# A change to a kernel

A Trainium2 kernel in raw Bass. Each change is traced through the code before it is run; then its result is given, and at the end why.

## The inputs

From the reference program:

~~~python
D_MODEL = 1024
BATCH = 1
SEQ = 128
DEPTH = 2
DEC_BATCH = 1
DEC_SEQ = 512
PAST_LEN = 128
GRID_W = 64
EPS = 1e-6
N_EVEN = (DEPTH + 1) // 2
N_ODD = DEPTH // 2
HG_DK = 128
HG_DV = 128
HG_HEADS = (D_MODEL // 2) // HG_DV
HG_CHUNK = 64
HEAD_DIM = 64
N_HEADS = (D_MODEL // 2) // HEAD_DIM
KV_HEADS = 2
Q_PER_KV = N_HEADS // KV_HEADS
WINDOW = 128
ATT_BLOCK = 128
ROPE_BASE = 10000.0
NEG_INF = -1e30
EVEN_IN = 3 * HG_HEADS * HG_DK + 2 * HG_HEADS * HG_DV + N_HEADS * HEAD_DIM + 2 * KV_HEADS * HEAD_DIM
EVEN_OUT = HG_HEADS * HG_DV + N_HEADS * HEAD_DIM
D_RNN = D_MODEL
RG_BLOCKS = 4
RG_BW = D_RNN // RG_BLOCKS
CONV_W = 4
RG_C = 8.0
PEER_HEADS = 8
PEER_NK = 128
PEER_EXPERTS = PEER_NK * PEER_NK
PEER_DK = 256
PEER_TOPK = 16
PEER_BLOCK = 128
kernel_name = 'hybrid_diffusion_prefix_step'
~~~

The reference program's inputs, by name, type and shape:

~~~text
x_prompt: float32 [1, 128, 1024]
x_sample: float32 [1, 512, 1024]
cache_k: float32 [1, 1, 128, 2, 64]
cache_v: float32 [1, 1, 128, 2, 64]
state_hgrn_fwd: float32 [1, 1, 4, 128, 128]
state_hgrn_bwd: float32 [1, 1, 4, 128, 128]
state_lru_fwd: float32 [1, 1, 1024]
state_lru_bwd: float32 [1, 1, 1024]
c: float32 [1, 1024]
c_ctx: float32 [1024]
norm1_g: float32 [2, 1024]
norm2_g: float32 [2, 1024]
w_mod: float32 [2, 1024, 6144]
b_mod: float32 [2, 6144]
w_in_even: float32 [1, 1024, 3328]
w_out_even: float32 [1, 1024, 1024]
hgrn_lb_fwd: float32 [2, 512]
hgrn_lb_bwd: float32 [2, 512]
hgrn_gnorm_g: float32 [1, 512]
attn_sink: float32 [1, 8]
w_in_odd: float32 [1, 1024, 2048]
w_out_odd: float32 [1, 1024, 1024]
conv_w: float32 [1, 4, 1024]
conv_b: float32 [1, 1024]
rg_w_a: float32 [1, 2, 4, 256, 256]
rg_b_a: float32 [1, 2, 1024]
rg_w_x: float32 [1, 2, 4, 256, 256]
rg_b_x: float32 [1, 2, 1024]
rg_lambda: float32 [1, 2, 1024]
peer_w_q: float32 [2, 1024, 2048]
peer_keys: float32 [2, 2, 8, 128, 128]
peer_u: float32 [2, 16384, 1024]
peer_v: float32 [2, 16384, 1024]
final_g: float32 [1024]
~~~

## The kernel

This version passes the check below. Parts that the changes do not touch are left out, as marked.

~~~python
from contextlib import ExitStack
import numpy as np
import concourse.bass as bass
from concourse import mybir
F32 = mybir.dt.float32
U32 = mybir.dt.uint32
ALU = mybir.AluOpType
ACT = mybir.ActivationFunctionType
AX = mybir.AxisListType
PHASES = ("mod", "even", "peer0", "odd", "peer1")
P = 128
D = 1024
KD = D // P
LP, LS = 128, 512
T = LP + LS
NB = T // P
SB = LS // P
# ... lines 18 to 21 left out
SLOTS = 10
NDIAG = 4
PER_HEAD = NB * TOPK
GROUP = 2
HG, CH = 4, 64
NCH = T // CH
SCH = LS // CH
NG, HD = 4, 64
SCALE = HD ** -0.5
RB = 4
# ... lines 32 to 37 left out
    def __init__(self, eng, sem, base=0, apart=False):
        self.eng, self.sem, self.base, self.n, self.apart = eng, sem, base, 0, apart
# ... lines 40 to 48 left out
def phase(nc, name, body):
    with ExitStack() as ctx:
        def sb(what, shape, dt=F32):
            return ctx.enter_context(nc.sbuf_tensor(f"{name}_{what}", shape, dt))
        def ps(what, cols):
            return ctx.enter_context(nc.psum_tensor(f"{name}_{what}", [P, cols], F32))
        used = []
        def sem(what):
            used.append(ctx.enter_context(nc.semaphore(f"{name}_{what}")))
            return used[-1]
# ... lines 59 to 68 left out
def norm_parts(sb, sem, pre, X, H, HT, ident, AB, ab_landed, ab_target, junk, tp):
# ... lines 70 to 75 left out
    def act(eng, x_ready=None):
# ... lines 77 to 86 left out
        for b in range(NB):
            eng.wait_ge(turned, b + 1)
            eng.activation(HT[:, :, b * P:(b + 1) * P], tp[b % 2][:, :].rearrange("p (k t) -> p k t", k=KD),
# ... lines 90 to 110 left out
def modulation(nc, X, ident, io):
    NCK = LAYERS * 6 * D // 512
    def body(sb, ps, sem):
# ... lines 114 to 125 left out
        with nc.Block() as block:
            @block.sync
            def _(sp):
                with sp.Fori(0, NCK // 2) as i:
                    for s in range(2):
                        sp.wait_ge(chunk_done, i * 2 + s + 1)
                        sp.dma_start(w[:, s, :], io["w_mod"][bass.ds(i * 2 + s, 1), :, :].rearrange("a p n -> (a p) n"))\
# ... lines 133 to 156 left out
            def _(dve):
# ... lines 158 to 161 left out
                with dve.Fori(0, NCK // 2) as i:
                    for s in range(2):
                        dve.wait_ge(chunk_done, i * 2 + s + 3)
                        dve.tensor_tensor(rows[:, bass.ds(i * 1024 + s * 512, 512)], out[s][0:2, :],
                                          bias[:, bass.ds(i * 1024 + s * 512, 512)], ALU.add).then_inc(chunk_read, 1)
# ... lines 167 to 173 left out
            def _(pe):
                pe.sem_inc(chunk_done, 2)
                pe.wait_ge(silu_done, 1)
                with pe.Fori(0, NCK // 2) as i:
# ... lines 178 to 185 left out
def load_mod(eng, io, dst, layer, section, landed):
    for c in range(2):
        lo = c * LAYERS * 6 * D + layer * 6 * D + section * D
        eng.dma_start(dst[:, c, :], broadcast_rows(io["mod_rows"], lo, D)).then_inc(landed, 16)
def project_and_peer(nc, X, H, HT, ident, iota16, layer, io):
    def body(sb, ps, sem):
# ... lines 192 to 234 left out
        landed = [sem(pre + f"landed{i}") for i in range(SLOTS)]
# ... lines 236 to 246 left out
        def heads(eng, body_of_head):
            with eng.Fori(0, HEADS - 1) as h:
# ... lines 249 to 252 left out
        with nc.Block() as block:
            @block.sync
            def _(sp):
# ... lines 256 to 265 left out
                with sp.Fori(0, HEADS - 1) as h:
                    sp.wait_ge(q_done, h * 2 + 2)
                    sp.dma_start(wq[:, :, :].rearrange("p k n -> p (k n)"),
                                 w_q[bass.ds(h + (layer * HEADS + 1), 1), :, :].rearrange("a p n -> (a p) n")).then_inc(wq_in, 16)
                    sp.wait_ge(sc_done, h * NB + NB)
                    sp.dma_start(keys[:, :, :].rearrange("p a n -> p (a n)"),
                                 kT[bass.ds(h + (layer * HEADS + 1), 1), :, :].rearrange("a p n -> (a p) n")).then_inc(keys_in, 16)
                sp.wait_ge(g2_in, 32)
            @block.gpsimd
            def _(pool):
                pool.wait_ge(h_ready, NB)
                def head(h, last):
                    for j in range(PER_HEAD):
                        if j % TOPK == 0:
                            pool.wait_ge(index_ready, h * NB + (j // TOPK + 1))
                        wait_apart(pool, slot_free, h * PER_HEAD + (j + 1))
                        pool.indirect_dma_start(ring[:, j % SLOTS, :], None, uv[:, :],
                                                bass.IndirectOffsetOnAxis(ap=index[:, j:j + 1], axis=0),
                                                element_offset=layer * EXPERTS * 2 * D)\
                            .then_inc(landed[j % SLOTS], 16)
                heads(pool, head)
            @block.scalar
            def _(act):
                def store_turned(b):
                    act.wait_ge(turned, b + 1)
                    act.activation(HT[:, :, b * P:(b + 1) * P], qp[:, :].rearrange("p (k t) -> p k t", k=KD),
# ... lines 292 to 324 left out
                def head(h, last):
                    for g in range(PER_HEAD // GROUP):
                        b, s = divmod(g, TOPK // GROUP)
                        act.wait_ge(dot_done, h * PER_HEAD + GROUP * (g + 1))
                        act.activation(acts[:, GROUP * g:GROUP * (g + 1)], dots[:, GROUP * g:GROUP * (g + 1)],
                                       ACT.Gelu_apprx_tanh).then_inc(act_done, 1)
                        if s == 2 and next_unit(b, last) is not None:
                            exponent(h * NB + (b + 1))
                        if not last and g == 14:
                            store_q(h + 1, 0)
                        if not last and g == 26:
                            store_q(h + 1, 1)
                        if not last and g == 28:
                            act.wait_ge(sc_done, h * NB + NB)
                            hand_q(h + 1)
                heads(act, head)
            @block.vector
            def _(dve):
# ... lines 343 to 429 left out
                def dot(h, j):
                    dve.wait_ge(landed[j % SLOTS], (h * (PER_HEAD // SLOTS) + (j // SLOTS + 1)) * 16)
# ... lines 432 to 445 left out
                def head(h, last):
                    r = None
                    for g in range(PER_HEAD // GROUP):
                        b, s = divmod(g, TOPK // GROUP)
                        for j in range(GROUP * g, GROUP * (g + 1)):
                            dot(h, j)
                        if g:
                            weight(h, g - 1)
                        nb = next_unit(b, last)
                        unit = h * NB + (b + 1)
                        if nb is not None:
                            if s == 0:
                                r = route_a(unit)
                            if s == 1:
                                route_b(r)
                            if s == 2:
                                route_c(r, nb)
                            if s == 3:
                                route_d(r, unit, nb)
                        if s == 3 and b:
                            add_unit(h, b - 1)
                    weight(h, PER_HEAD // GROUP - 1)
                    add_unit(h, NB - 1)
                heads(dve, head)
            @block.tensor
            def _(pe):
                pe.sem_inc(slot_free, SLOTS)
                def project(b):
                    if b >= 2:
                        pe.wait_ge(gated, b - 1)
                    for k in range(KD):
                        if b == 0 and k % 2 == 0:
                            pe.wait_ge(w_in[k // 2], 16)
                        for lo in (0, 512):
                            last = pe.matmul(acc[b % 2][:, lo:lo + 512], H[:, b, k * P:(k + 1) * P],
                                             w_out[:, k, lo:lo + 512], start=(k == 0), stop=(k == KD - 1))
                    last.then_inc(projected, 1)
# ... lines 483 to 489 left out
                def first_query(b):
# ... lines 491 to 495 left out
                    for a in range(2):
                        for k in range(KD):
                            last = pe.matmul(q0[:, a * P:(a + 1) * P], wq[:, k, a * P:(a + 1) * P],
                                             HT[:, k, b * P:(b + 1) * P], start=(k == 0), stop=(k == KD - 1))
                    last.then_inc(q0_done, 1)
                def query(h, n):
# ... lines 502 to 506 left out
                    for lo, hi in ((0, LS), (LS, T)):
                        last = pe.matmul(qp[:, lo:hi], wq[:, k, half * P:(half + 1) * P], HT[:, k, lo:hi],
# ... lines 509 to 519 left out
                    for a in range(2):
                        last = pe.matmul(sc[:, a * NK:(a + 1) * NK], qT[:, a, b * P:(b + 1) * P], keys[:, a, :],
                                         start=True, stop=True)
                    last.then_inc(sc_done, 1)
                for b in range(NB):
                    project(b)
                    if b >= 1:
                        turn(b - 1)
                    if b >= 2:
                        first_query(b - 2)
                    if b == 2:
                        scores(0, 0, None)
                turn(NB - 1)
                first_query(NB - 2)
                first_query(NB - 1)
                pe.wait_ge(q0_done, NB)
                pe.sem_inc(q_done, 2)
                def head(h, last):
                    for b in range(NB):
                        nb = next_unit(b, last)
                        if nb is not None:
                            scores(h + 1 if nb == 0 else h, nb, h * NB + (b + 1))
                        pe.wait_ge(added, h * NB + (1 if b == 0 else b))
                        for e in range(TOPK):
                            j = b * TOPK + e
                            pe.wait_ge(diag_done, h * PER_HEAD + (j + 1))
                            for lo in (0, 512):
                                last_mm = pe.matmul(acc[b % 2][:, lo:lo + 512], diag[:, j % NDIAG, :],
                                                    ring[:, j % SLOTS, D + lo:D + lo + 512],
                                                    start=(e == 0), stop=(e == TOPK - 1))
                            last_mm.then_inc(slot_free, 1)
                            if not last and j % 3 == 2 and j // 3 < 2 * KD:
                                query(h + 1, j // 3)
                heads(pe, head)
# ... lines 554 to 560 stand in the diff
        lb = sb("lb", [P, 2, HG])
        oml = sb("oml", [P, 2, HG])
        gn = sb("gn", [P, HG])
        reset = sb("reset", [P, T])
        tri = sb("tri", [P, 2, P])
        AB = sb("ABe", [P, 2, 2, D])
        work = lambda n: sb(n, [P, T])
        Q, SQ = work("Q"), work("SQ")
        V = sb("V", [P, NB, P])
        Vm = sb("Vm", [P, NB, 2, P])
        ZG = sb("ZG", [P, NB, P])
        ON = sb("ON", [P, NB, P])
        K = [work("Kf"), work("Kb")]
        G = [work("Gf"), work("Gb")]
        B = [work("Bf"), work("Bb")]
        QI = [work("QIf"), work("QIb")]
        KI = [work("KIf"), work("KIb")]
        QB = [work("QBf"), work("QBb")]
        KL = [work("KLf"), work("KLb")]
        KLT = [work("KLTf"), work("KLTb")]
        AT = [work("ATf"), work("ATb")]
        EBL = sb("EBL", [P, 2, NCH])
        S = [sb("Sf", [P, NCH + 1, P]), sb("Sb", [P, NCH + 1, P])]
        SS = sb("SS", [P, NB])
        RT = sb("RT", [P, NB])
        RS = sb("RS", [P, NB])
        D0, D1, D2, D3 = (ps(f"D{i}", 1024) for i in range(4))
        mod_in, lb_in, gn_in, watt_in = sem("e_mod_in"), sem("lb_in"), sem("gn_in"), sem("watt_in")
# ... lines 589 to 595 stand in the diff
        kl_done, klt_psum, klt_done = sem("kl_done"), sem("klt_psum"), sem("klt_done")
        at_psum, at_done, u_done, s_done = sem("at_psum"), sem("at_done"), sem("u_done"), sem("s_done")
        o_done, o_sq, ss_done, rt_done = sem("o_done"), sem("o_sq"), sem("ss_done"), sem("rt_done")
        on_done, on_turned, head_done, dstep = sem("on_done"), sem("on_turned"), sem("head_done"), sem("dstep")
        states_done = sem("states_done")
        st_free = sem("st_free")
        DSTEPS = 31
        NCONST = 12
        first = [0, CH - 1]
        final = [CH - 1, 0]
        middle = [CH // 2 - 1, CH // 2]
        def by_chunk(t):
            return t[:, :].rearrange("p (c t) -> p c t", t=CH)
        def at_step(t, i):
            return by_chunk(t)[:, :, i:i + 1].broadcast_to([P, NCH, CH])
        with nc.Block() as block:
            @block.sync
            def _(sp):
                load_mod(sp, io, AB[:, 0, :, :], 0, 1, mod_in)
                load_mod(sp, io, AB[:, 1, :, :], 0, 0, mod_in)
# ... lines 616 to 633 stand in the diff
            @block.gpsimd
            def _(pool):
                c = Count(pool, consts)
                c.add(pool.memset(reset[:, :], 1.0))
                c.add(pool.memset(tri[:, :, :], 1.0))
                c.add(pool.memset(Vm[:, :, :, :], 0.0))
                for d in range(2):
                    c.add(pool.memset(AT[d][:, :], 0.0))
                    c.add(pool.memset(S[d][:, SCH + d * (NCH - SCH - 1), :], 0.0))
                c.wait()
                c.add(pool.memset(by_chunk(reset)[:, :, 0:1], 0.0))
                c.add(pool.affine_select(out=tri[:, 0, :], in_=tri[:, 0, :], compare_op=ALU.is_ge, fill=0.0,
                                         base=0, pattern=[[1, P]], channel_multiplier=-1))
                c.add(pool.affine_select(out=tri[:, 1, :], in_=tri[:, 1, :], compare_op=ALU.is_ge, fill=0.0,
                                         base=0, pattern=[[-1, P]], channel_multiplier=1))
                c.wait()
                c.add(pool.affine_select(out=tri[:, 0, CH:P], in_=tri[:, 0, CH:P], compare_op=ALU.is_ge, fill=0.0,
                                         base=-CH, pattern=[[0, CH]], channel_multiplier=1))
                c.add(pool.affine_select(out=tri[:, 1, 0:CH], in_=tri[:, 1, 0:CH], compare_op=ALU.is_ge, fill=0.0,
                                         base=CH - 1, pattern=[[0, CH]], channel_multiplier=-1))
                assert c.n == NCONST
                with pool.Fori(0, HG) as h:
                    pool.wait_ge(v_done, h * 2 + 2)
                    wait_apart(pool, u_done, h * 2 + 1)
                    for half in range(2):
                        rows = slice(half * CH, half * CH + CH)
                        pool.tensor_copy(Vm[rows, :, half, :], V[rows, :, :]).then_inc(vm_done, 1)
            @block.scalar
            def _(act):
                act.wait_ge(lb_step, 2)
                act.activation(lbe[:, :, :, :], lbe[:, :, :, :], ACT.Exp).then_inc(lb_exp, 1)
                n_act(act)
                act.wait_ge(lb_ready, 1)
                with act.Fori(0, HG) as h:
                    act.wait_ge(head_done, h + 1)
                    for d, (src, p) in enumerate(((D0, proj[0]), (D1, proj[1]))):
# ... lines 670 to 672 left out
                    act.wait_ge(proj[2], h + 1)
                    act.activation(SQ[:, :], D0[:, 0:T], ACT.Sigmoid).then_inc(sig_done, 1)
                    act.wait_ge(sig_done, h * 3 + 3)
                    for d in range(2):
                        act.activation(G[d][:, :], G[d][:, :], ACT.Ln, scale=oml[:, d, bass.ds(h, 1)],
                                       bias=lb[:, d, bass.ds(h, 1)]).then_inc(ln_done, 1)
# ... lines 679 to 684 left out
                    act.wait_ge(proj[3], h + 2)
                    vg = D1[:, :].rearrange("p (b n) -> p b n", n=2 * P)
                    act.activation(V[:, 0:SB, :], vg[:, :, 0:P], ACT.Copy).then_inc(v_done, 1)
                    act.activation(V[:, SB, :], D0[:, T:T + P], ACT.Copy).then_inc(v_done, 1)
                    act.activation(ZG[:, 0:SB, :], vg[:, :, P:2 * P], ACT.Sigmoid)
                    act.activation(ZG[:, SB, :], D0[:, T + P:T + 2 * P], ACT.Sigmoid).then_inc(zg_sig, 1)
# ... lines 691 to 698 left out
            def _(dve):
                dve.sem_inc(head_done, 1)
# ... lines 701 to 704 left out
                c.add(dve.tensor_tensor(lbe[:, :, :, :], lbr[:, :, :, :],
                                        lbx[:, :, :].unsqueeze(2).broadcast_to([P, 2, 2, HG]), ALU.subtract))
# ... lines 707 to 718 left out
                with dve.Fori(0, HG) as h:
                    r = Count(dve, dstep, h * DSTEPS)
                    for d in range(2):
                        dve.wait_ge(sig_done, h * 3 + (d + 1))
                        r.add(dve.tensor_scalar(K[d][:, :], K[d][:, :], oml[:, d, bass.ds(h, 1)], None, ALU.mult))
                    dve.wait_ge(sig_done, h * 3 + 3)
                    dve.tensor_tensor(Q[:, :], D0[:, 0:T], SQ[:, :], ALU.mult).then_inc(q_made, 1)
                    for d in range(2):
                        dve.wait_ge(ln_done, h * 2 + (d + 1))
                        step = slice(None, None, -1) if d else slice(None)
# ... lines 729 to 745 left out
                    vg = D1[:, :].rearrange("p (b n) -> p b n", n=2 * P)
                    dve.tensor_tensor(ZG[:, 0:SB, :], ZG[:, 0:SB, :], vg[:, :, P:2 * P], ALU.mult).then_inc(vg_read, 1)
                    dve.tensor_tensor(ZG[:, SB, :], ZG[:, SB, :], D0[:, T + P:T + 2 * P], ALU.mult).then_inc(vg_read, 1)
# ... lines 749 to 753 left out
                    dve.wait_ge(s0_in, h * 32 + 32)
                    dve.wait_ge(st_free, h + 1)
                    def advance(d, src, dst, chunk):
                        if chunk < SCH:
                            U = (D0, D1)[d][:, chunk * P:(chunk + 1) * P]
                        else:
                            U = (D2, D3)[d][:, T + (chunk - SCH) * P:T + (chunk - SCH + 1) * P]
                        return dve.scalar_tensor_tensor(out=S[d][:, dst, :], in0=S[d][:, src, :],
                                                        scalar=EBL[:, d, chunk:chunk + 1], in1=U,
                                                        op0=ALU.mult, op1=ALU.add)
                    dve.wait_ge(u_done, h * 2 + 3)
                    for i in range(SCH - 1):
                        r.add(advance(0, i, i + 1, i))
                        r.add(advance(1, SCH - 1 - i, SCH - 2 - i, SCH - 1 - i))
                        if i < 1:
                            r.add(advance(0, SCH, SCH + 1, SCH))
                            r.add(advance(1, NCH - 1, SCH, NCH - 1))
                        if i == 1:
                            advance(0, SCH + 1, NCH, NCH - 1).then_inc(s_done, 1)
                            advance(1, SCH, NCH, SCH).then_inc(s_done, 1)
                        if i < SCH - 2:
                            r.wait()
                    r.wait()
                    dve.sem_inc(states_done, 1)
                    dve.wait_ge(o_sq, h + 1)
                    r.add(dve.tensor_reduce(SS[:, :], ON[:, :, :], AX.X, ALU.add))
                    r.wait()
                    dve.tensor_scalar(SS[:, :], SS[:, :], 1.0 / P, EPS, ALU.mult, ALU.add).then_inc(ss_done, 1)
                    dve.wait_ge(rt_done, h + 1)
                    r.add(dve.reciprocal(RS[:, :], RT[:, :]))
                    r.wait()
                    r.add(dve.tensor_tensor(ON[:, :, :], D2[:, 0:T].rearrange("p (b v) -> p b v", v=P),
                                            RS[:, :].unsqueeze(2).broadcast_to([P, NB, P]), ALU.mult))
                    r.wait()
                    dve.tensor_tensor(ON[:, :, :], ON[:, :, :], ZG[:, :, :], ALU.mult).then_inc(on_done, 1)
                    dve.wait_ge(on_turned, h + 1)
                    dve.tensor_scalar(YT[:, :, bass.ds(h * P, P)], D3[:, 0:T].rearrange("p (b t) -> p b t", t=P),
                                      gn[:, bass.ds(h, 1)], None, ALU.mult).then_inc(head_done, 1)
                    assert r.n == DSTEPS, r.n
            @block.tensor
            def _(pe):
                pe.sem_inc(proj[3], 1)
                pe.sem_inc(u_done, 1)
# ... lines 797 to 824 stand in the diff
                            last = pe.transpose(dst[:, b * P:(b + 1) * P], KL[d][:, b * P:(b + 1) * P], ident[:, :])
                        last.then_inc(klt_psum, 1)
                    for d, dst in enumerate((D2, D3)):
                        pe.wait_ge(klt_done, h * 2 + (d + 1))
                        for b in range(NB):
                            t = slice(b * P, (b + 1) * P)
                            last = pe.matmul(dst[:, t], KI[d][:, t], QI[d][:, t], start=True, stop=True)
                        last.then_inc(at_psum, 1)
                    pe.wait_ge(vm_done, h * 2 + 2)
                    pe.wait_ge(q_made, h + 1)
                    pe.wait_ge(vg_read, h * 2 + 2)
                    for d, (dst, extra) in enumerate(((D0, D2), (D1, D3))):
                        for b in range(NB):
                            out = dst[:, b * 2 * P:(b + 1) * 2 * P] if b < SB else extra[:, T:T + 2 * P]
                            if b == SB:
                                pe.wait_ge(at_done, h * 2 + (d + 1))
                            last = pe.matmul(out, KLT[d][:, b * P:(b + 1) * P],
# ... lines 842 to 853 stand in the diff
                                last = pe.matmul(D2[half * CH:(half + 1) * CH, t], QB[d][:, c * CH:(c + 1) * CH],
# ... lines 855 to 864 stand in the diff
        ROT = (2 * NG + 2) * HD
        cos = sb("cos", [P, SB, HD])
        sin = sb("sin", [P, SB, HD])
        QK = sb("QK", [P, NB, ROT])
        TR = sb("TR", [P, 2, ROT])
        VA = sb("VA", [P, NB, P])
        QT = sb("QT", [P, NG + 1, T])
        KT = QT[:, NG, :]
        QG = sb("QG", [P, T])
        CK = sb("CK", [P, P])
        CKT = sb("CKT", [P, P])
        CV = sb("CV", [P, P])
        band = sb("band", [P, 4, P])
        sink = sb("sink", [P, 2, NG])
        LG = sb("LG", [P, 2, 4 * P])
        PR = sb("PR", [P, 2, 4 * P])
        PT = sb("PT", [P, 2, 4 * P])
        mx = sb("mx", [P, 2 * NB])
        nm = sb("nm", [P, 2 * NB])
        den = sb("den", [P, 2 * NB])
        es = sb("es", [P, 2 * NB])
        rd = sb("rd", [P, 2 * NB])
        A = [ps(f"A{i}", 1024) for i in range(4)]
        L = [A[0][:, 0:512], A[0][:, 512:1024]]
        TP = [A[1][:, 0:512], A[1][:, 512:1024]]
        O = A[2]
        tables_in, ctx_in, sink_in, kv_out = sem("tables_in"), sem("ctx_in"), sem("sink_in"), sem("kv_out")
        mask_step, projected, evacuated = sem("mask_step"), sem("projected"), sem("evacuated")
        turned, t_stored, raw_k = sem("a_turned"), sem("a_stored"), sem("raw_k")
        rot_step, v_stored = sem("rot_step"), sem("v_stored")
        g_staged, lg_done, nm_done, exp_done = sem("g_staged"), sem("lg_done"), sem("nm_done"), sem("a_exp")
        pn_done, tp_done, pt_done, pv_done, o_stored = (sem(n) for n in ("pn_done", "tp_done", "pt_done", "pv_done", "o_stored"))
        astep = sem("astep")
        U = 2 * NB
        def spans(b):
# ... lines 900 to 904 left out
            hi = min(b + 2, SB)
            out.append((2, KT[:, b * P:hi * P]))
# ... lines 907 to 915 left out
        with nc.Block() as block:
# ... lines 917 to 938 left out
            def _(act):
# ... lines 940 to 951 left out
                with act.Fori(0, NG) as g:
                    act.wait_ge(pv_done, g * U + 1)
                    act.activation(QG[:, :], QT[:, bass.ds(g, 1), :].rearrange("p a t -> p (a t)"), ACT.Copy).then_inc(g_staged, 1)
                    for s in range(U + 1):
                        if s < U:
                            b, kv = divmod(s, 2)
                            lo, hi = columns(b)
                            c = slice(lo * P, hi * P)
# ... lines 960 to 962 left out
                            act.activation(es[:, s:s + 1], sink[:, kv, bass.ds(g, 1)], ACT.Exp,
                                           bias=nm[:, s:s + 1]).then_inc(exp_done, 1)
                        if s >= 1:
                            lo, hi = columns((s - 1) // 2)
                            c = slice(lo * P, hi * P)
# ... lines 968 to 970 left out
                    act.activation(YT[:, :, bass.ds(g * P + HG * P, P)],
                                   O[:, 0:T].rearrange("p (b t) -> p b t", t=P), ACT.Copy).then_inc(o_stored, 1)
            @block.vector
            def _(dve):
                dve.wait_ge(tables_in, 32)
                r = Count(dve, rot_step)
                for b in range(SB):
# ... lines 978 to 980 left out
                    head = lambda t: t.rearrange("p (n d) -> p n d", d=HD)
                    quarter = lambda t: t.rearrange("p (n a w f) -> p n a w f", a=2, w=2, f=HD // 4)
                    table = lambda t: t[:, b, :].unsqueeze(1).broadcast_to([P, n, HD])
                    r.add(dve.tensor_tensor(head(TR[:, 0, :]), head(z), table(cos), ALU.mult))
# ... lines 985 to 994 left out
                with dve.Fori(0, NG) as g:
                    r = Count(dve, astep, g * (3 * U))
                    for s in range(U + 1):
                        if s < U:
                            b, kv = divmod(s, 2)
                            lo, hi = columns(b)
                            c = slice(lo * P, hi * P)
# ... lines 1002 to 1006 left out
                            dve.tensor_scalar(nm[:, s:s + 1], mx[:, s:s + 1], sink[:, kv, bass.ds(g, 1)], -1.0,
                                              ALU.max, ALU.mult).then_inc(nm_done, 1)
                        if s >= 1:
                            q = s - 1
                            lo, hi = columns(q // 2)
                            c = slice(lo * P, hi * P)
# ... lines 1013 to 1021 left out
            def _(pe):
                for b in range(NB):
# ... lines 1024 to 1026 left out
                    for lo, hi in ((0, 512), (512, ROT + P)):
                        for k in range(KD):
                            last = pe.matmul(A[b % 2][:, lo:hi], HT[:, k, b * P:(b + 1) * P], watt[:, k, lo:hi],
# ... lines 1030 to 1047 left out
                with pe.Fori(0, NG) as g:
                    pe.wait_ge(g_staged, g + 1)
                    def logits(s):
                        b, kv = divmod(s, 2)
                        rows = slice(kv * HD, (kv + 1) * HD)
# ... lines 1053 to 1061 left out
                    for s in range(1, U + 2):
# ... lines 1063 to 1070 left out
                        if s >= 2:
# ... lines 1072 to 1076 left out
                            lo, hi = columns(b)
                            for n in range(lo, hi):
                                last = pe.matmul(O[kv * HD:(kv + 1) * HD, b * P:(b + 1) * P],
                                                 values(b, n)[:, kv * HD:(kv + 1) * HD], PT[:, q % 2, n * P:(n + 1) * P],
                                                 start=(n == lo), stop=(n == hi - 1))
                            last.then_inc(pv_done, 1)
    phase(nc, "att", body)
def even_mixer(nc, X, HT, YT, ident, io):
    with ExitStack() as ctx:
        watt = ctx.enter_context(nc.sbuf_tensor("watt", [P, KD, 6 * P], F32))
        hgrn(nc, X, HT, YT, watt, ident, io)
        attention(nc, X, HT, YT, watt, ident, io)
def rglru(nc, X, HT, YT, ident, io):
    def body(sb, ps, sem):
# ... lines 1091 to 1110 left out
        R, I, AA, HH = ([[sb(f"{n}{d}{c}", [P, T]) for c in range(W)] for d in range(2)] for n in ("R", "I", "AA", "HH"))
        Dp = [ps(f"D{i}", 1024) for i in range(4)]
        mod_in, chan_in = sem("l_mod_in"), sem("chan_in")
        n_act, n_dve, n_pe, h_stored, n_stored = norm_parts(sb, sem, "l_", X, YT, HT, ident, AB, mod_in, 64, Dp[2][:, :], Dp[0:2])
# ... lines 1115 to 1121 left out
        with nc.Block() as block:
            @block.sync
            def _(sp):
# ... lines 1125 to 1127 left out
                with sp.Fori(0, RB) as n:
                    sp.wait_ge(gt_done, n * W + 1)
                    sp.dma_start(w[:, :, :].rearrange("p k n -> p (k n)"),
                                 io["w_lru"][bass.ds(n, 1), :, :].rearrange("a p n -> (a p) n")).then_inc(w_in, 16)
                    sp.wait_ge(rg_done, n * (4 * W) + 1)
                    sp.dma_start(wrg[:, :, :, :].rearrange("p k m n -> p (k m n)"),
                                 io["w_rg"][bass.ds(n, 1), :, :].rearrange("a p n -> (a p) n")).then_inc(wrg_in, 16)
# ... lines 1135 to 1139 left out
            def _(pool):
                for c in range(W):
                    for lo, hi in ((0, 2), (LS + 2, LS + 5), (XP - 1, XP)):
                        pool.memset(xp[c][:, lo:hi], 0.0).then_inc(pads, 1)
            @block.scalar
            def _(act):
# ... lines 1146 to 1148 left out
                with act.Fori(0, RB) as n:
                    for c in range(W):
                        act.wait_ge(xr_done, n * W + (c + 1))
                        act.activation(xp[c][:, 2:LS + 2], Dp[c][:, 0:LS], ACT.Copy)
                        act.activation(xp[c][:, LS + 5:XP - 1], Dp[c][:, LS:T], ACT.Copy).then_inc(xp_done, 1)
# ... lines 1154 to 1159 left out
                    for d in range(2):
                        for c in range(W):
                            for dst, bias in ((R, BA), (I, BX)):
                                act.wait_ge(rg_done, n * (4 * W) + (i + 2))
                                act.activation(dst[d][c][:, :], Dp[i % 4][:, 0:T], ACT.Sigmoid,
# ... lines 1165 to 1179 left out
            def _(dve):
# ... lines 1181 to 1214 left out
                with dve.Fori(0, RB) as n:
                    r = Count(dve, lstep, n * LSTEPS)
                    r.add(dve.tensor_copy(par[:, :, :], chan[:, bass.ds(n * W, W), :]))
                    r.wait()
                    for c in range(W):
# ... lines 1220 to 1228 left out
                        for lo, hi, at in ((0, LS, 0), (LS, T, 3)):
                            last = dve.scalar_tensor_tensor(out=xc[c][:, lo:hi], in0=xp[c][:, lo + at + 3:hi + at + 3],
                                                            scalar=par[:, c, TAPS + 3:TAPS + 4], in1=cv[c][:, lo + at:hi + at],
# ... lines 1232 to 1242 left out
                    for d in range(2):
                        for c in range(W):
# ... lines 1245 to 1247 left out
                            for k, (lo, hi, h0) in enumerate(((0, LS, par[:, c, H0 + d:H0 + d + 1]), (LS, T, 0.0))):
                                t = slice(hi - 1, lo - 1 if lo else None, -1) if d else slice(lo, hi)
# ... lines 1250 to 1253 left out
                            end = LS if d else T - 1
                            r.add(dve.tensor_copy(ends[:, d, bass.ds(n * W + c, 1)], HH[d][c][:, end:end + 1]))
# ... lines 1256 to 1259 left out
                    for c in range(W):
                        dve.tensor_tensor(YT[:, :, bass.ds((n * W + c) * P, P)],
# ... lines 1262 to 1265 left out
            def _(pe):
# ... lines 1267 to 1270 left out
                with pe.Fori(0, RB) as n:
                    pe.wait_ge(w_in, n * 16 + 16)
                    pe.wait_ge(sig_done, n * (4 * W) + 1)
                    for part, done in ((0, xr_done), (1, gt_done)):
                        for c in range(W):
                            for lo, hi in ((0, LS), (LS, T)):
                                for k in range(KD):
                                    last = pe.matmul(Dp[2 * part + c][:, lo:hi], w[:, k, (part * W + c) * P:(part * W + c + 1) * P],
                                                     HT[:, k, lo:hi], start=(k == 0), stop=(k == KD - 1))
# ... lines 1280 to 1283 left out
                    for d in range(2):
                        for c in range(W):
                            for ax in range(2):
# ... lines 1287 to 1290 left out
                                for lo, hi in ((0, LS), (LS, T)):
                                    for k in range(W):
                                        last = pe.matmul(Dp[i % 4][:, lo:hi], wrg[:, k, 2 * d + ax, c * P:(c + 1) * P],
                                                         xc[k][:, lo:hi], start=(k == 0), stop=(k == W - 1))
# ... lines 1295 to 1300 left out
def finish(nc, X, io):
    def body(sb, ps, sem):
# ... lines 1303 to 1308 left out
        with nc.Block() as block:
            @block.sync
            def _(sp):
                sp.dma_start(fg[:, :], broadcast_rows(io["final_g"], 0, D)).then_inc(fg_in, 16)
                for b in range(NB):
                    sp.wait_ge(y_done, b + 1)
                    dst = io["y_sample"][0, b * P:(b + 1) * P, :] if b < SB else io["y_prompt"][0, :, :]
                    sp.dma_start(dst, Y[:, b, :]).then_inc(y_out, 16)
# ... lines 1317 to 1332 left out
                dve.wait_ge(fg_in, 16)
                for b in range(NB):
                    dve.scalar_tensor_tensor(out=Y[:, b, :], in0=X[:, b, :], scalar=rs[:, b:b + 1],
                                             in1=fg[:, :], op0=ALU.mult, op1=ALU.mult).then_inc(y_done, 1)
    phase(nc, "fin", body)
def build(nc, io):
    with ExitStack() as ctx:
        X = ctx.enter_context(nc.sbuf_tensor("X", [P, NB, D], F32))
        ident = ctx.enter_context(nc.sbuf_tensor("ident", [P, P], F32))
        iota16 = ctx.enter_context(nc.sbuf_tensor("iota16", [P, TOPK], F32))
        HY = ctx.enter_context(nc.sbuf_tensor("HY", [P, NB, D], F32))
        HT = ctx.enter_context(nc.sbuf_tensor("HT", [P, KD, T], F32))
        constants(nc, iota16)
        for name in PHASES:
            if name == "mod":
                modulation(nc, X, ident, io)
            elif name == "even":
                even_mixer(nc, X, HT, HY, ident, io)
            elif name == "odd":
                rglru(nc, X, HT, HY, ident, io)
            else:
                project_and_peer(nc, X, HY, HT, ident, iota16, int(name[-1]), io)
        finish(nc, X, io)
def constants(nc, iota16):
    with nc.Block() as block:
        @block.gpsimd
        def _(pool):
            pool.iota(iota16[:, :], pattern=[[1, TOPK]], base=0, channel_multiplier=0,
                      allow_small_or_imprecise_dtypes=True)
def lay_out(a):
    def tiles(w, n):
        k, cols = w.shape
        return np.ascontiguousarray(w.reshape(k // P, P, cols // n, n).transpose(2, 1, 0, 3)).reshape(cols // n, P, -1)
    out = {k: a[k] for k in ("x_prompt", "x_sample", "b_mod", "norm1_g", "norm2_g", "final_g", "cache_k", "cache_v",
# ... lines 1367 to 1374 stand in the diff
    wo = np.concatenate([wo[:n], wo[n:].reshape(2, NG, HD, D).transpose(1, 0, 2, 3).reshape(-1, D)])
    out["w_out"] = np.stack([wo, a["w_out_odd"][0]])
    lb = np.stack([a["hgrn_lb_fwd"], a["hgrn_lb_bwd"]])
    out["hgrn_lb"] = np.ascontiguousarray(lb.reshape(2, 2, HG, P).transpose(3, 0, 1, 2))
    out["gnormT"] = np.ascontiguousarray(a["hgrn_gnorm_g"].reshape(HG, P).T)
    out["state0"] = np.stack([a["state_hgrn_fwd"][0, 0], a["state_hgrn_bwd"][0, 0]])
    ch = np.concatenate([a["conv_w"][0], a["conv_b"], a["rg_b_a"][0], a["rg_b_x"][0], a["rg_lambda"][0],
                         a["state_lru_fwd"][0], a["state_lru_bwd"][0]])
    out["channels"] = np.ascontiguousarray(ch.reshape(13, KD, P).transpose(2, 1, 0))
    wi = a["w_in_odd"][0]
    out["w_lru"] = np.stack([tiles(np.concatenate([wi[:, D + n * 256:D + (n + 1) * 256], wi[:, n * 256:(n + 1) * 256]],
                                                  axis=1), 4 * P)[0] for n in range(RB)])
    rg = np.stack([a["rg_w_a"][0], a["rg_w_x"][0]], axis=1)
    out["w_rg"] = np.ascontiguousarray(rg.reshape(4, RB, 2, P, 256).transpose(1, 3, 2, 0, 4)).reshape(RB, P, -1)
    t = np.arange(LS)
    inv = (1.0 / (np.float32(10000.0) ** (np.arange(HD // 4, dtype=np.float32) / np.float32(HD // 4)))).astype(np.float32)
    pos = np.stack([t // 64, t % 64], axis=1).astype(np.float32)
    ang = pos[:, :, None] * inv
    cos = np.stack([np.cos(ang)] * 2, axis=2)
    sin = np.stack([-np.sin(ang), np.sin(ang)], axis=2)
    for name, table in (("rope_cos", cos), ("rope_sin", sin)):
        out[name] = np.ascontiguousarray(table.reshape(SB, P, HD).transpose(1, 0, 2)).astype(np.float32)
    cond = np.stack([a["c"][0], a["c_ctx"]])
    out["condT"] = np.ascontiguousarray(cond.reshape(2, KD, P).transpose(2, 1, 0))
    out["w_mod"] = np.concatenate([tiles(a["w_mod"][l], 512) for l in range(LAYERS)])
    out["w_q"] = np.concatenate([tiles(a["peer_w_q"][l], 2 * P) for l in range(LAYERS)])
    out["keysT"] = np.ascontiguousarray(a["peer_keys"].transpose(0, 2, 4, 1, 3)).reshape(LAYERS * HEADS, P, 2 * NK)
    out["uv"] = np.concatenate([a["peer_u"], a["peer_v"]], axis=2).reshape(LAYERS * EXPERTS, 2 * D)
    return out
OUTS = [("y_prompt", (1, LP, D)), ("y_sample", (1, LS, D)), ("new_k", (1, 1, LP, 2, HD)), ("new_v", (1, 1, LP, 2, HD)),
        ("new_hf", (1, 1, HG, P, P)), ("new_hb", (1, 1, HG, P, P)), ("new_lf", (1, 1, D)), ("new_lb", (1, 1, D))]
def kernel(**inputs):
    import concourse.bacc as bacc
    from concourse.bass_utils import run_bass_kernel_spmd
    nc = bacc.Bacc("TRN2", target_bir_lowering=False, num_devices=1)
    arrays = lay_out({k: np.asarray(v) for k, v in inputs.items()})
    io, given = {}, {}
    for name, a in arrays.items():
        given["in_" + name] = a
        io[name] = nc.dram_tensor("in_" + name, a.shape, mybir.dt.from_np(a.dtype), kind="ExternalInput").ap()
    for name, shape in OUTS:
        io[name] = nc.dram_tensor("out_" + name, shape, F32, kind="ExternalOutput").ap()
    io["mod_rows"] = nc.dram_tensor("scratch_mod_rows", (2 * LAYERS * 6 * D,), F32, kind="Internal").ap()
# ... lines 1418 to 1420 left out
~~~

## The check

Each version is built for the chip and then run in the instruction-level simulator with its race detector on. The run must end, and the outputs must be finite and agree with the reference within bounds. A version can fail by a data race, a semaphore race, a deadlock, NaN or inf, wrong values, a read of memory that it has not written, or a refusal by the build. The simulator fills memory that was never written with NaN and refuses most reads of bytes that still belong to an earlier tile.

## Change 1, to the kernel above

~~~diff
--- before.py
+++ after.py
@@ -554,7 +554,8 @@
     phase(nc, f"peer{layer}", body)
 def hgrn(nc, X, HT, YT, watt, ident, io):
     def body(sb, ps, sem):
-        wh = sb("wh", [P, KD, 5 * P])
+        wfb = sb("wfb", [P, KD, 2 * P])
+        wqvg = sb("wqvg", [P, KD, 3 * P])
         lbr = sb("lbr", [P, 2, 2, HG])
         lbx = sb("lbx", [P, 2, HG])
         lbe = sb("lbe", [P, 2, 2, HG])
@@ -589,7 +590,7 @@
         n_act, n_dve, n_pe, h_stored, n_stored = norm_parts(sb, sem, "e_", X, YT, HT, ident, AB, mod_in, 64, D2[:, :], [D0, D1])
         consts, czero = sem("consts"), sem("czero")
         lb_step, lb_exp, lb_ready = sem("lb_step"), sem("lb_exp"), sem("lb_ready")
-        wh_in, s0_in, st_out = sem("wh_in"), sem("s0_in"), sem("st_out")
+        wfb_in, wqvg_in, s0_in, st_out = (sem(n) for n in ("wfb_in", "wqvg_in", "s0_in", "st_out"))
         proj = [sem(f"proj_{n}") for n in "fbqv"]
         sig_done, q_made, ln_done, diff_done, exp_done = (sem(n) for n in ("sig_done", "q_made", "ln_done", "diff_done", "e_exp"))
         v_done, zg_sig, vg_read, vm_done = (sem(n) for n in ("v_done", "zg_sig", "vg_read", "vm_done"))
@@ -616,18 +617,32 @@
                 sp.dma_start(lbr[:, :, :, :], io["hgrn_lb"]).then_inc(lb_in, 16)
                 sp.dma_start(gn[:, :], io["gnormT"]).then_inc(gn_in, 16)
                 sp.sem_inc(st_free, 1)
-                with sp.Fori(0, HG) as h:
-                    sp.wait_ge(proj[3], h + 1)
-                    sp.dma_start(wh[:, :, :].rearrange("p k n -> p (k n)"),
-                                 io["w_hgrn"][bass.ds(h, 1), :, :].rearrange("a p n -> (a p) n")).then_inc(wh_in, 16)
-                    sp.wait_ge(head_done, h + 1)
+                def weights(tile, name, h, landed):
+                    sp.dma_start(tile[:, :, :].rearrange("p k n -> p (k n)"),
+                                 io[name][bass.ds(h, 1), :, :].rearrange("a p n -> (a p) n")).then_inc(landed, 16)
+                def first_states(h):
                     sp.dma_start(S[0][:, 0, :], io["state0"][0, bass.ds(h, 1), :, :].rearrange("a p n -> (a p) n")).then_inc(s0_in, 16)
                     sp.dma_start(S[1][:, SCH - 1, :], io["state0"][1, bass.ds(h, 1), :, :].rearrange("a p n -> (a p) n")).then_inc(s0_in, 16)
+                def head(h, last):
+                    if not last:
+                        sp.wait_ge(proj[1], h + 1)
+                        weights(wfb, "w_hgrn_fb", h + 1, wfb_in)
+                        sp.wait_ge(proj[3], h + 2)
+                        weights(wqvg, "w_hgrn_qvg", h + 1, wqvg_in)
                     sp.wait_ge(s_done, h * 2 + 2)
                     sp.dma_start(io["new_hf"][0, 0, bass.ds(h, 1), :, :].rearrange("a p n -> (a p) n"), S[0][:, NCH, :]).then_inc(st_out, 16)
                     sp.dma_start(io["new_hb"][0, 0, bass.ds(h, 1), :, :].rearrange("a p n -> (a p) n"), S[1][:, NCH, :]).then_inc(st_out, 16)
                     sp.wait_ge(st_out, h * 32 + 32)
                     sp.sem_inc(st_free, 1)
+                    if not last:
+                        sp.wait_ge(head_done, h + 2)
+                        first_states(h + 1)
+                weights(wfb, "w_hgrn_fb", 0, wfb_in)
+                weights(wqvg, "w_hgrn_qvg", 0, wqvg_in)
+                first_states(0)
+                with sp.Fori(0, HG - 1) as h:
+                    head(h, False)
+                head(HG - 1, True)
                 sp.dma_start(watt[:, :, :].rearrange("p k n -> p (k n)"), io["w_att"]).then_inc(watt_in, 16)
                 sp.wait_ge(st_out, 32 * HG)
                 sp.wait_ge(watt_in, 16)
@@ -797,28 +812,29 @@
                 n_pe(pe)
                 pe.wait_ge(h_stored, n_stored)
                 pe.wait_ge(consts, NCONST)
-                with pe.Fori(0, HG) as h:
-                    def project(dst, col):
-                        for lo, hi in ((0, LS), (LS, T)):
-                            for k in range(KD):
-                                last = pe.matmul(dst[:, lo:hi], wh[:, k, col * P:(col + 1) * P], HT[:, k, lo:hi],
-                                                 start=(k == 0), stop=(k == KD - 1))
-                        return last
-                    pe.wait_ge(wh_in, h * 16 + 16)
-                    pe.wait_ge(head_done, h + 1)
-                    project(D0, 0).then_inc(proj[0], 1)
-                    project(D1, 1).then_inc(proj[1], 1)
+                def project(dst, w, col):
+                    for lo, hi in ((0, LS), (LS, T)):
+                        for k in range(KD):
+                            last_mm = pe.matmul(dst[:, lo:hi], w[:, k, col * P:(col + 1) * P], HT[:, k, lo:hi],
+                                                start=(k == 0), stop=(k == KD - 1))
+                    return last_mm
+                pe.wait_ge(wfb_in, 16)
+                project(D0, wfb, 0).then_inc(proj[0], 1)
+                project(D1, wfb, 1).then_inc(proj[1], 1)
+                def head(h, final_head):
+                    pe.wait_ge(wqvg_in, h * 16 + 16)
                     pe.wait_ge(sig_done, h * 3 + 1)
-                    project(D0, 2).then_inc(proj[2], 1)
+                    project(D0, wqvg, 0).then_inc(proj[2], 1)
                     pe.wait_ge(sig_done, h * 3 + 2)
                     for b in range(NB):
                         dst = D1[:, b * 2 * P:(b + 1) * 2 * P] if b < SB else D0[:, T:T + 2 * P]
                         if b == SB:
                             pe.wait_ge(q_made, h + 1)
                         for k in range(KD):
-                            last = pe.matmul(dst, HT[:, k, b * P:(b + 1) * P], wh[:, k, 3 * P:5 * P],
+                            last = pe.matmul(dst, HT[:, k, b * P:(b + 1) * P], wqvg[:, k, P:3 * P],
                                              start=(k == 0), stop=(k == KD - 1))
                     last.then_inc(proj[3], 1)
+                    pe.wait_ge(head_done, h + 1)
                     for d, dst in enumerate((D2, D3)):
                         pe.wait_ge(kl_done, h * 2 + (d + 1))
                         for b in range(NB):
@@ -842,12 +858,14 @@
                                              Vm[:, b, :, :].rearrange("p c v -> p (c v)"), start=True, stop=True)
                         last.then_inc(u_done, 1)
                     pe.wait_ge(at_done, h * 2 + 2)
-                    pe.wait_ge(states_done, h + 1)
                     for b in range(NB):
                         t = slice(b * P, (b + 1) * P)
                         for d in range(2):
                             pe.matmul(D2[:, t], AT[d][:, t], V[:, b, :], start=(d == 0), stop=False,
                                       skip_group_check=True)
+                    pe.wait_ge(states_done, h + 1)
+                    for b in range(NB):
+                        t = slice(b * P, (b + 1) * P)
                         for half in range(2):
                             c = 2 * b + half
                             for d in range(2):
@@ -855,10 +873,18 @@
                                                  S[d][:, c, :], start=False, stop=(d == 1 and half == 1),
                                                  skip_group_check=True)
                     last.then_inc(o_done, 1)
+                    if not final_head:
+                        pe.wait_ge(wfb_in, h * 16 + 32)
+                        project(D0, wfb, 0).then_inc(proj[0], 1)
                     pe.wait_ge(on_done, h + 1)
                     for b in range(NB):
                         last = pe.transpose(D3[:, b * P:(b + 1) * P], ON[:, b, :], ident[:, :])
                     last.then_inc(on_turned, 1)
+                    if not final_head:
+                        project(D1, wfb, 1).then_inc(proj[1], 1)
+                with pe.Fori(0, HG - 1) as h:
+                    head(h, False)
+                head(HG - 1, True)
     phase(nc, "hgrn", body)
 def attention(nc, X, HT, YT, watt, ident, io):
     def body(sb, ps, sem):
@@ -1367,8 +1393,9 @@
                              "attn_sink")}
     w = a["w_in_even"][0]
     n = HG * P
-    out["w_hgrn"] = np.stack([tiles(np.concatenate([w[:, s * n + h * P:s * n + (h + 1) * P] for s in (1, 2, 0, 3, 4)],
-                                                   axis=1), 5 * P)[0] for h in range(HG)])
+    for name, parts in (("w_hgrn_fb", (1, 2)), ("w_hgrn_qvg", (0, 3, 4))):
+        out[name] = np.stack([tiles(np.concatenate([w[:, s * n + h * P:s * n + (h + 1) * P] for s in parts], axis=1),
+                                    len(parts) * P)[0] for h in range(HG)])
     wq = w[:, 5 * n:5 * n + 2 * NG * HD].reshape(D, 2, NG, HD).transpose(0, 2, 1, 3).reshape(D, -1)
     out["w_att"] = tiles(np.concatenate([wq, w[:, 5 * n + 2 * NG * HD:]], axis=1), 6 * P)[0]
     wo = a["w_out_even"][0]
~~~

### Trace

1. The diff, hunk by hunk.
 - Tiles: `wh` (5·P columns) becomes `wfb` (2·P) and `wqvg` (3·P), the same bytes in total.
 - Semaphores: `wh_in` becomes `wfb_in` and `wqvg_in`.
 - Sync queue: two weight loads per head, first states loaded after `head_done`, the last head peeled off.
 - Tensor queue, top: `project` takes a weight tile. Head 0's f and b projections go before the loop, and the `head_done` wait moves below the v/g projection.
 - Tensor queue, output: the `AT`·`V` matmuls into D2 run for all blocks ahead of `states_done`. A second loop adds `QB`·`S`.
 - Tensor queue, tail: the next head's f projection into D0 follows `o_done`, and b into D1 follows `on_turned`.
 - `lay_out`: `w_hgrn` splits in two.

2. Weights and layout. The old column order was parts (1, 2, 0, 3, 4): f, b, q, v, g. The new ones are (1, 2) and (0, 3, 4). `project(D0, wqvg, 0)` takes q, and `wqvg[:, k, P:3 * P]` takes v and g, as `3 * P:5 * P` did. `tiles(..., len(parts) * P)[0]` gives [P, KD·256] and [P, KD·384], which match the flattened tiles. The inputs are named by `out[name]`, and `kernel` makes `io` from those names. This is consistent.

3. Can a weight tile be overwritten while it is read? `wfb` for head h+1 follows `sp.wait_ge(proj[1], h + 1)`. proj[1] counts b projections, so value 1 means head 0's f and b matmuls are done (matmuls complete in program order). `wqvg` follows `proj[3] >= h + 2`; `pe.sem_inc(proj[3], 1)` makes 2 the value after head 0. Reads wait for `wqvg_in >= 16, 32, 48, 64` and `wfb_in >= 16`, then `h * 16 + 32` = 32, 48, 64. Each next load is issued only after the previous tile was consumed, so no two increments are in flight on one semaphore.

4. Do the queues wait in a circle? For h=0, the sync queue waits for proj[1]≥1 and proj[3]≥2, which need the initial loads, Pool's `consts` and ACT/DVE progress. Then `s_done >= 2` needs `s0_in >= 32`, given by `first_states(0)`, and `st_free >= 1`, given at the start. After the stores st_free is 2, and `head_done >= 2` comes from DVE's final `YT` write plus the initial increment. Then `first_states(1)` lets DVE pass `s0_in >= 64`. The Tensor queue needs `wfb_in >= 32`, issued before the s_done wait. At h=3 no next load is expected on either side. No cycle appears.

5. Are first states written too early? `S[0][:, 0, :]` and `S[1][:, SCH - 1, :]` are slots 0 and 7. Pool memsets touch slots 8 of `S[0]` and 9 of `S[1]`, which are disjoint. For the next head, `head_done >= h + 2` follows `on_done` and thus ON, which is built from D2 after `o_done` in the dependency chain (the `o_sq` producer is left out). The Tensor reads of S precede `on_turned` on the same in-order queue, and `on_turned` gates `head_done`.

6. Is D0 free for the early f projection? DVE's `advance` reads D0 as U for chunks 0 to 7. The last `r.wait()` precedes `dve.sem_inc(states_done, 1)`, and the Tensor queue waited for it in this head. D1 is covered by the same wait. ACT reads the new f and b only after `head_done >= h + 1`, so G and K are not overwritten early. The q projection still waits for `sig_done >= h * 3 + 1`.

7. Moved wait: `pe.wait_ge(head_done, h + 1)` now sits before the `KL` transposes into D2 and D3. Between the old and new places only D0 and D1 are written, while the previous head's tail reads D2 and D3. That closes with the moved line itself.

8. Moved wait: `states_done`. Block b=4 of the `AT` loop writes D2[:, 512:640], in D2's second bank (512 to 1023). DVE's `advance` for chunks 8 and 9 reads D2[:, 640:768] and D2[:, 768:896], in that same bank. Before, `states_done` ordered the two; now the Tensor queue has waited only for `at_done`. The bytes differ, but the Trainium skill's PSUM page makes any two engines on one bank and quadrant at once a collision. DVE reads the bank in its first two iterations, and the Tensor queue gets there after eight matmuls, so an overlap is possible and depends on timing.

9. Split accumulation. Does a partial sum survive between the loops? In D2's first bank lie blocks b=0 to 3, columns 0:128 to 384:512, each 128 partitions high. The first loop runs as follows.
 - b=0: d=0 with `start=(d == 0)` clears the bank's written bits and writes; d=1 adds.
 - b=1: d=0 with start clears all bits of the whole 2 KiB bank in all four quadrants, including block 0's columns, then sets only columns 128:256.
 - b=2 and b=3 do the same again.
 After the loop, only columns 384:512 have their bits set in this bank. Block 4 is alone in the second bank among these groups and keeps its bits.

10. The second loop, b=0, half=0, d=0: the matmul into D2[0:64, 0:128] has `start=False`. Its bits are clear, so it overwrites the `AT`·`V` sum and sets the bits; d=1 then adds. Half=1 does the same on partitions 64:128. Blocks 1 and 2 go likewise. Block 3 and block 4 accumulate properly. The skill states this outcome for two groups open in one bank and quadrant: the sum is overwritten with no error. `skip_group_check=True` means the group check is set aside on these matmuls.

11. Before the change each block ran its start, its second `AT` matmul and all its `QB` matmuls before the next block's start, so nothing pending was cleared. The new order is what opens four groups at once in one bank. Blocks 0 to 2 of D2 then lack the within-chunk term for every head, though they hold finite numbers.

12. Reach: ON takes D2[:, 0:T], is normalised and gated, and goes into `YT` and the output projection. So 384 of the 512 sample rows lose a main term of four heads. That is far from rounding error.

13. Weighing. The lost `AT`·`V` sums occur on every schedule and end in finite, wrong outputs. The shared bank in step 8 is a second, timing-dependent fault that could be reported as a bank conflict earlier in the run. The certain fault ranks first: wrong values are expected, with the bank conflict as the runner-up.

Verdict before the run: it gives wrong values (chance of passing: 3 in 100).

### Result

The version failed with a data race.

~~~text
PsumBankConflict: PSUM bank conflict (core 0): DVE READ(hgrn_D2) and the earlier PE WRITE(hgrn_D2) both use PSUM bank 5, partitions 0-31, and nothing orders them: the earlier instruction is PE instruction #360 and engine DVE is only synchronized with PE instructions through #350.
Prior Instruction I-862 :  PE Matmult out=[dt.float32@hgrn_D2_set+512:[[1024, 128], [1, 128]]] in=[dt.float32@hgrn_V_set+512:[[640, 128], [1, 128]], dt.float32@hgrn_ATb_set+512:[[640, 128], [1, 128]]] start_tensor_calc=False stop_tensor_calc=False tile_size=(128, 128) tile_position=(0, 0) 
Current Instruction I-576 : DVE TensorScalarPtr out=[dt.float32@hgrn_Sf_set+1152:[[1408, 128], [1, 128]]] in=[dt.float32@hgrn_Sf_set+1024:[[1408, 128], [1, 128]], dt.float32@hgrn_EBL_set+8:[[20, 128], [1, 1]], dt.float32@hgrn_D2_set+640:[[1024, 128], [1, 128]]] op0=AluOpType.mult reverse0=False op1=AluOpType.add reverse1=False apply_transpose=False is_tensor_scalar_addr=False is_scalar_tensor_tensor=True is_tensor_tensor_scan=False negate_second_output=False  update:S[hgrn_dstep]++1
~~~

## Trying a fix

Step 8 found it: PE #360 is block 4's `ATb` matmul at `hgrn_D2`+512; DVE reads chunk 8 at +640, both bank 5. `s_done` at `h * 2 + 2` follows DVE's D2 reads. Steps 9 and 10's cleared bits need one start per bank.

~~~diff
--- before.py
+++ after.py
@@ -861,6 +861,8 @@
                     for b in range(NB):
                         t = slice(b * P, (b + 1) * P)
+                        if b == SB:
+                            pe.wait_ge(s_done, h * 2 + 2)
                         for d in range(2):
-                            pe.matmul(D2[:, t], AT[d][:, t], V[:, b, :], start=(d == 0), stop=False,
+                            pe.matmul(D2[:, t], AT[d][:, t], V[:, b, :], start=(d == 0 and b % SB == 0), stop=False,
                                       skip_group_check=True)
                     pe.wait_ge(states_done, h + 1)
~~~

The second `s_done` increment comes after DVE has read chunks 8 and 9, so block 4 no longer meets those reads. Starts remain at blocks 0 and 4, one per bank; blocks 1 to 3 find clear bits and overwrite, and all sums then survive into the `QB` loop. DVE needs nothing further from the Tensor queue before `s_done`, so no circle arises. The remaining risk is a hidden ordering fault around the early `D0` or `D1` projections, whose readers are partly left out. Chance of passing: 87 in 100.

The patched version passed the check.

In this run the check found nothing unordered and the outputs agreed; the patched version was not run on a chip. It cures the fault: a real wait precedes block 4, and the starts left are those of blocks 0 and 4. It gives up only block 4's overlap with DVE's first two iterations, keeping its two matmuls ahead of `states_done`. The wait and the changed start were tested together. The message bears out the need for an order, which a start flag does not give; the need for the changed start rests on the PSUM page, not on a run.

## Why change 1 failed

The deciding rule, from the message and the Trainium skill's PSUM page, is that two engines on one bank and quadrant must be ordered even when they touch different bytes. Before the change `pe.wait_ge(states_done, h + 1)` stood ahead of the first `AT` matmul, and `dve.sem_inc(states_done, 1)` follows the last `advance`.

On a chip, overlapping accesses would raise the collision error with wrong reads, and the cleared written bits would lose sums without any error.

The trace in hindsight. Step 8 found the reported pair, but step 13 ranked it second. Step 8 concluded that "an overlap is possible and depends on timing". That holds for a chip, but step 13 carried it over to the checker, as if the checker needed the two accesses to coincide. It objects when "nothing orders them", and the printed lines settle that: in the failing version block 4 waits for `at_done`, and of the waits printed around the `AT` and `QB` matmuls only the one on `states_done` comes after the reads of chunks 8 and 9. The fault was therefore certain for the checker. It arises during head 0, long before outputs are compared, so the bank conflict had to be ranked ahead of the wrong values.

Steps 9 to 11 are sound by the PSUM page. Step 12's wrong values were not seen in a run, because the check stopped first. The counts in step 8 (eight matmuls ahead of block 4, columns 640:768 and 768:896) hold. Step 6 counts one chunk too many: `for i in range(SCH - 1)` makes `advance` read chunks 0 to 6 from D0 and chunks 7 down to 1 from D1, but its conclusion that `states_done` covers both stands.

To carry over. When a semaphore wait moves below matmuls, check every bank and quadrant those matmuls write against other engines' reads and writes that only that wait ordered; a missing order found so is reported before any wrong value reaches the comparison. When an accumulation loop is split, also check whether later starts clear the written bits of sums still open in that bank.
